# A change to a kernel

A Trainium2 kernel in raw Bass. Each change is traced through the code before it is run; then its result is given, and at the end why.

## The inputs

From the reference program:

~~~python
D_MODEL = 1024
BATCH = 1
SEQ = 512
DEPTH = 1
DEC_BATCH = 8
DEC_SEQ = 16
PAST_LEN = 512
CHUNK = 64
D_CONV = 1024
CONV_W = 3
N_RET_HEADS = 4
RET_DK = 256
RET_DV = 512
D_RET_QK = N_RET_HEADS * RET_DK
D_RET_V = N_RET_HEADS * RET_DV
D_FF = 2816
ROPE_BASE = 10000.0
LN_EPS = 1e-5
GN_EPS = 1e-6
ALPHA = (2 * DEPTH) ** 0.25
BETA = (8 * DEPTH) ** -0.25
SPLITS = (D_CONV, D_CONV, D_CONV, D_RET_QK, D_RET_QK, D_RET_V, D_RET_V, D_MODEL, D_MODEL)
D_IN = sum(SPLITS)
kernel_name = "hybrid_shortconv_retention_macaron_deepnorm_step"
_drawn_inputs = setup_inputs
def setup_inputs(seed: int = 0) -> dict:
    key = jax.random.key(seed)
    ks = jax.random.split(key, 24)
    f32 = jnp.float32
    def nrm(k, shape, scale):
        return jax.random.normal(k, shape, f32) * scale
    def gain(k):
        return 1.0 + nrm(k, (DEPTH, D_MODEL), 0.02)
    def bias(k):
        return nrm(k, (DEPTH, D_MODEL), 0.02)
    col_scale = jnp.concatenate([
        jnp.full((n,), BETA if i in (2, 5) else 1.0, f32) for i, n in enumerate(SPLITS)])
    return {
        "x_prompt": nrm(ks[0], (BATCH, SEQ, D_MODEL), 1.0),
        "x_sample": nrm(ks[1], (DEC_BATCH, DEC_SEQ, D_MODEL), 1.0),
        "cache_conv": nrm(ks[2], (DEPTH, DEC_BATCH, CONV_W - 1, D_CONV), 1.0),
        "state_ret": nrm(ks[3], (DEPTH, DEC_BATCH, N_RET_HEADS, RET_DK, RET_DV), 1.0),
        "ln1_g": gain(ks[4]),
        "ln1_b": bias(ks[5]),
        "ffn1_w_up": nrm(ks[6], (DEPTH, D_MODEL, 2 * D_FF), D_MODEL ** -0.5),
        "ffn1_w_down": nrm(ks[7], (DEPTH, D_FF, D_MODEL), BETA * D_FF ** -0.5),
        "w_in": nrm(ks[8], (DEPTH, D_MODEL, D_IN), D_MODEL ** -0.5) * col_scale,
        "conv_w": nrm(ks[9], (DEPTH, CONV_W, D_CONV), CONV_W ** -0.5),
        "w_conv_br": nrm(ks[10], (DEPTH, D_CONV, D_MODEL), BETA * D_CONV ** -0.5),
        "w_ret_br": nrm(ks[11], (DEPTH, D_RET_V, D_MODEL), BETA * D_RET_V ** -0.5),
        "w_out": nrm(ks[12], (DEPTH, D_MODEL, D_MODEL), BETA * D_MODEL ** -0.5),
        "ln2_g": gain(ks[13]),
        "ln2_b": bias(ks[14]),
        "ffn2_w_up": nrm(ks[15], (DEPTH, D_MODEL, 2 * D_FF), D_MODEL ** -0.5),
        "ffn2_w_down": nrm(ks[16], (DEPTH, D_FF, D_MODEL), BETA * D_FF ** -0.5),
        "ln3_g": gain(ks[17]),
        "ln3_b": bias(ks[18]),
    }
def setup_inputs(seed=0):
    import zlib
    import numpy as np
    out = dict(_drawn_inputs(seed))
    spreads = {}
    factors = {'ln2_g': 2.717, 'ln2_b': 2.836, 'ln3_g': 2.875, 'ln3_b': 2.903}
    for name, (base, spread) in spreads.items():
        noise = np.random.default_rng([zlib.crc32(name.encode()), seed]).standard_normal(out[name].shape)
        drawn = base * np.exp(spread * noise) if base else spread * noise
        out[name] = __import__('jax').numpy.asarray(drawn.astype(out[name].dtype))
    for name, factor in factors.items():
        out[name] = (out[name] * factor).astype(out[name].dtype)
    return out
~~~

## The kernel

This version passes the check below. Parts that the changes do not touch are left out, as marked.

~~~python
from contextlib import ExitStack
import concourse.bass as bass
import numpy as np
from concourse import mybir
D = 1024
NP, NS_, TS = 512, 8, 16
NT = NP + NS_ * TS
TT = NT // 128
PT = NP // 128
HALF = NT // 2
KT = D // 128
D_FF = 2816
# ... lines 13 to 15 left out
H, DK, DV = 4, 256, 512
# ... lines 17 to 32 left out
NQRAW = 2
HEAD_CHUNKS = 9
SWISH_TILES = 3
# ... lines 36 to 38 left out
HEAD_BANKS = 62
SPLIT = (FFN_CHUNKS + SPLIT_AT, CHUNKS - FFN_CHUNKS + SPLIT_AT)
PROJECTIONS = [(what, j) for j, more in enumerate((("s0", "s1", "gc1"), ("s2", "s3", "gr1"), ("s4", "gc2", "gr2"),
                                                 ("s5", "gc3")))
               for what in ("cc", "ch", "q", "k") + more + ("cb",)]
QUAD_COUNT = (QUADS, len(PROJECTIONS), QUADS)
QUAD_START = (0, QUADS, QUADS + len(PROJECTIONS))
QUAD_GROUP = (4, len(PROJECTIONS), 4)
PROJ = QUAD_START[1]
PROJ_BANKS = 2 * 4 + 3 * QUADS + 2 * TT * len(GROUPS) + 2 * TT + 2 * 4
HEADS_BANKS = PROJ_BANKS + 3 * len(PROJECTIONS) + 1 + 2 * 2 + 2 * KT
# ... lines 50 to 66 left out
    return PROJECTIONS[q][0] in ("q", "k") or is_gate(q) or is_swish(q)
# ... lines 68 to 72 left out
HT_S, HT_M, HT_Q, HT_K, HT_G, HT_W = 0, 512, 640, 768, 773, 776
# ... lines 74 to 80 left out
    def add(self, k=1):
        self.at += k
A11, S12, A12, S3, A22, S4 = range(6)
SLOT = {A11: 0, S12: 1, A12: 3, S3: 4, A22: 5, S4: 6}
def operand_order(stage):
    order = [(0, what) for what in range(6)]
    quads, group = QUAD_COUNT[stage], QUAD_GROUP[stage]
# ... lines 88 to 100 left out
def chain_order(stage):
    order = []
    quads, group = QUAD_COUNT[stage], QUAD_GROUP[stage]
# ... lines 104 to 133 left out
def build_layer(nc, a):
# ... lines 135 to 137 left out
    with ctx:
# ... lines 139 to 191 left out
        xin = Region(h_at).take("xin", [128, KT, NT])
        ct = [nc.alloc_sbuf_tensor_at(f"ct{n}", [128, 4, NT], f32, offset=at + 4 * HALF)
# ... lines 194 to 199 left out
        def result_tile(q):
            return ccbuf if PROJECTIONS[q][0] == "cc" else ctp[q % 2]
        hm = Region()
        cos, sin = hm.take("cos", [128, NT]), hm.take("sin", [128, NT])
        ht = hm.take("ht", [128, HT_W])
        state = hm.take("state", [128, 4, 2 * DV])
        og_at = hm.at
        qh, ql = hm.take("qh", [128, 2, NT], f32r), hm.take("ql", [128, 2, NT], f32r)
        kh, kl = hm.take("kh", [128, 2, NT], f32r), hm.take("kl", [128, 2, NT], f32r)
        om = Region(og_at)
        ogh, ogl = om.take("ogh", [128, 4, NT], f32r), om.take("ogl", [128, 4, NT], f32r)
        qx = hm.take("qx", [128, 2, 144])
        gate_r = Region(xh_at).take("gate_r", [128, KT, NT])
        mix = Region(xl_at).take("mix", [128, KT, NT])
# ... lines 214 to 224 left out
        sc = hm.take("sc", [128, 1424])
        rot = Region(rot_at).take("rot", [128, 2, NT])
        on = Region(hm.at).take("on", [128, 5, DV])
        qkr = Region(hm.at)
        q_raw, k_raw = qkr.take("q_raw", [128, 2, NT]), qkr.take("k_raw", [128, 2, NT])
        hm.level_with(vh_at)
        sch, scl = hm.take("sch", [128, 1280], f32r), hm.take("scl", [128, 1280], f32r)
        rope = Region(hm.at).take("rope", [128, 2, NT])
        sk = Region(og_at)
        k4 = [sk.take(n, [128, DK], f32r) for n in ("k4h", "k4l")]
        sv = Region(hm.at + 2 * 4 * NT)
        v4 = [sv.take(n, [128, DV], f32r) for n in ("v4h", "v4l")]
        sg = hm.take("sg", [128, 4, NT])
# ... lines 238 to 241 left out
        zh, zl = cm.take("zh", [128, KT, NT], f32r), cm.take("zl", [128, KT, NT], f32r)
# ... lines 243 to 259 left out
        psum_full, psum_free = sem("psum_full"), sem("psum_free")
        x_in = [sem(f"x_in{n}") for n in range(len(X_PIECES))]
        consts_in, z_in, ln_in, table_in, rope_in, cache_in = (
            sem(n) for n in ("consts_in", "z_in", "ln_in", "table_in", "rope_in", "cache_in"))
# ... lines 264 to 268 left out
        qk_in = sem("qk_in")
# ... lines 270 to 272 left out
        act_done = sem("act_done")
# ... lines 274 to 281 left out
        packed = sem("packed")
        keys_masked = sem("keys_masked")
        swish_sig_made, swish_made, swish_in, k4_made = (
            sem(n) for n in ("swish_sig_made", "swish_made", "swish_in", "k4_made"))
        conv_ready = sem("conv_ready")
        state_in = [sem(f"state_in{i}") for i in range(4)]
# ... lines 288 to 304 left out
            return v.rearrange("p m (h c) -> p (m h) c", h=2)
        def tiles_of(v):
            return v[:, :, :].rearrange("p (m h) c -> p m (h c)", h=2)
        def four(v):
# ... lines 309 to 314 stand in the diff
            return v.rearrange("p (a b) -> p a b", a=2)
        def one(v):
            return v.rearrange("p o k -> p (o k)")
        def gated_parts(n):
            dp, pt = (n // 2, n % 2) if n < 4 else (n - 4, None)
            dvs = slice(2 * dp, 2 * dp + 2)
            if n < 4:
# ... lines 322 to 324 left out
                return part(ogh), part(ogl), tmp, part(sg)
            at = 1024 if n == 4 else 0
            return (ogh[:, dvs, NP:NT], ogl[:, dvs, NP:NT],
                    ogt[:, at:at + 256].rearrange("p (k r) -> p k r", k=2), sg[:, dvs, NP:NT])
        U_V, U_K, U_SC, U_O0, U_OP, U_G, U_T = 0, 5, 10, 14, 15, 19, 21
        U_O1, U_SP, U_T5, U_S1A, U_OUT, U_S1B, U_S0 = 25, 26, 28, 30, 34, 38, 54
        assert U_S0 == U_S1B + 4 + 2 * KT - 4
        assert U_S0 + 8 == HEAD_BANKS
        @block.sync
        def _(sync):
            ck, qk = Count(), Count()
            def load(n):
                for _ in range(n):
                    c = ck.at
                    if c >= NSPL:
                        sync.wait_ge(chunk_used, c - NSPL + 1)
                    if c in SPLIT:
                        sync.dma_start(raw[:, c % NSPL, halves[0]], a["weights"][c][:, halves[0]]
                                       ).then_inc(raw_half[SPLIT.index(c)], 16)
                        sync.dma_start(raw[:, c % NSPL, halves[1]], a["weights"][c][:, halves[1]]
                                       ).then_inc(raw_loaded[c % NSPL], 16)
                    else:
                        sync.dma_start(raw[:, c % NSPL, :], a["weights"][c]).then_inc(raw_loaded[c % NSPL], 16)
                    ck.add()
            def load_quad(stage):
# ... lines 350 to 352 left out
                for part, what in ((0, S3), (1, A22)):
                    slot = 2 * (n % NQRAW) + part
                    if n >= NQRAW:
                        sync.wait_ge(quad_ready, operand(n - NQRAW, what))
                    sync.dma_start(qraw[:, slot, :], a["quads"][2 * n + part]).then_inc(quad_loaded[slot], 16)
# ... lines 358 to 362 left out
            def ffn(k):
                if k == 0:
                    load_x(0)
                load(1)
# ... lines 367 to 370 left out
                load(2)
                if k == 1:
                    sync.wait_ge(merged_ready, KT)
                    for slot in range(4):
                        sync.wait_ge(state_out[slot], 32 * H)
                load_quad(2 * k)
                load_quad(2 * k)
                load(3)
                for g in range(1, len(GROUPS)):
                    load(2)
                    load_quad(2 * k)
                    load(1)
                    for _ in range(3):
                        load_quad(2 * k)
                    load(1)
            def spill(q):
                if not is_spilled(q):
                    return
                what, j = PROJECTIONS[q]
# ... lines 390 to 393 left out
                elif is_swish(q):
                    sync.wait_ge(swish_made, swishes(q + 1))
                    (h0, m0), (h1, m1) = swish_tiles(int(what[1]))
                    dst = (a["swish"][h0, :, m0:m1 + 1, :] if h0 == h1 else
                           a["swish"][h0:h1 + 1, :, m0, :].rearrange("h p c -> p h c"))
# ... lines 399 to 402 left out
            def projections():
                load(3)
# ... lines 405 to 407 left out
                load(3)
                load_quad(1)
                load(1)
                sync.wait_ge(gate_made, 4)
                sync.dma_start(a["gate_c"][:, 0:2, :], yr[:, 0:2, :]).then_inc(gates_saved, 16)
                sync.dma_start(a["gate_r"][:, 0:2, :], yr[:, 2:4, :]).then_inc(gates_saved, 16)
# ... lines 414 to 433 stand in the diff
            for n in range(KT // 2):
                ms = slice(2 * n, 2 * n + 2)
                sync.dma_start(gate_r[:, ms, :], a["gate_r"][:, ms, :]).then_inc(gate_r_in[n], 16)
                sync.dma_start(mix[:, ms, :], a["mix"][:, ms, :]).then_inc(mix_in[n], 16)
                if n in (0, 2):
                    load(1)
            load(KT)
# ... lines 441 to 448 left out
        def _(pool):
# ... lines 450 to 463 left out
            def low():
# ... lines 465 to 468 left out
                if c in SPLIT:
# ... lines 470 to 472 left out
                    pool.tensor_tensor(wl[:, r, halves[0]], raw[:, r, halves[0]], wh[:, r, halves[0]].bitcast(f32),
                                       ALU.subtract).then_inc(low_half[n], 1)
                pool.wait_ge(raw_loaded[r], 16 * (c // NSPL + 1))
                pool.wait_ge(hi_loaded[r], 16 * (c // NSPL + 1 - len(range(r, FIRST_HI, NSPL))))
                pool.tensor_tensor(wl[:, r, part], raw[:, r, part], wh[:, r, part].bitcast(f32),
                                   ALU.subtract).then_inc(chunk_split, 1)
# ... lines 479 to 519 left out
            def projections():
# ... lines 521 to 531 left out
                for _ in range(len(PROJECTIONS) - 5):
# ... lines 533 to 535 left out
            for _ in range(KT - 1 + H * HEAD_CHUNKS + KT - 1):
# ... lines 537 to 545 left out
        def _(pe):
# ... lines 547 to 575 left out
            def unit(w_of, x_hi, x_lo, kts, x_wait=None):
                b = bank(2)
                for half in range(2):
# ... lines 579 to 584 left out
                    last.then_inc(psum_full, 1)
            def by_halves(own, w_ofs, x, kts, before_half, chunk_each=False, before_unit=None,
                          before_k=None):
                for half in range(2):
                    before_half(half)
                    c = slice(half * HALF, (half + 1) * HALF)
                    for u, w_of in enumerate(w_ofs):
# ... lines 592 to 598 left out
                        if half == 1:
                            last.then_inc(psum_full, 2)
# ... lines 601 to 615 left out
            def natural(n_chunks, l_hi, l_lo, before=None, ends_stage=False, led=None):
                b0 = bk.at - LEAD if led is not None else bk.at
                def product(s, k, t):
# ... lines 619 to 624 left out
                    if k == 2 * n_chunks - 1:
                        last.then_inc(psum_full, 1)
# ... lines 627 to 647 left out
            def last_down(led, h0, by_tile):
                b0 = bk.at - LEAD
                def product(s, half, k, t):
# ... lines 651 to 656 left out
                    if k == 3:
                        last.then_inc(psum_full, 1)
# ... lines 659 to 680 left out
            def first_down():
                slots, b0 = [], bk.at
                def product(n, t, k):
# ... lines 684 to 686 left out
                    if k == 1:
                        last.then_inc(psum_full, 1)
# ... lines 689 to 729 left out
            def quad(n):
# ... lines 731 to 756 left out
                product(w, SLOT[S4], b22, False).then_inc(psum_full, banks_of(n))
# ... lines 758 to 792 left out
            def to_T(pieces):
                kept = zr.at // TT * 2 * TT
                for t, q in pieces:
# ... lines 796 to 807 left out
                    last.then_inc(psum_full, 1)
# ... lines 809 to 843 left out
            def transposed(srcs, done=True):
# ... lines 845 to 850 left out
                last.then_inc(psum_full, 1)
# ... lines 852 to 854 left out
            def state_products(group, slots):
                for bb in slots:
# ... lines 857 to 862 left out
                    last.then_inc(psum_full, 2)
            def cross(group, i):
                b = bank()
                for bb in range(4):
                    pe.wait_ge(state_in[bb], i * 48 + 16 * (group + 1))
# ... lines 868 to 872 left out
                if group == 0:
                    pe.wait_ge(psum_free, bk(U_O0 - (U_O0 + 1)))
# ... lines 875 to 877 left out
                last.then_inc(psum_full, 1)
            def head(i):
# ... lines 880 to 884 left out
                for j in range(TT):
# ... lines 886 to 892 left out
                    if j != 3:
                        last.then_inc(psum_full, 1)
# ... lines 895 to 897 left out
                for t in range(PT):
# ... lines 899 to 903 left out
                    last.then_inc(psum_full, 1)
# ... lines 905 to 907 left out
                pe.wait_ge(psum_free, u0 + U_G)
# ... lines 909 to 913 left out
                for d in range(2):
# ... lines 915 to 919 left out
                    last.then_inc(psum_full, 1)
# ... lines 921 to 964 left out
        def _(act):
# ... lines 966 to 972 left out
            def full(n=1):
                b = bk.at % 8
                bk.add(n)
                act.wait_ge(psum_full, bk())
                return b
# ... lines 978 to 1003 left out
            def window(ffn):
# ... lines 1005 to 1017 left out
                b = full(2)
# ... lines 1019 to 1052 left out
            def quad(n):
# ... lines 1054 to 1078 left out
                full(banks_of(n))
# ... lines 1080 to 1099 left out
            def to_T(pieces):
                copied = []
                for t, q in pieces:
                    b = transposed_bank(full(), t, q)
# ... lines 1104 to 1125 left out
            first_hi_part(1)
            first_hi_part(2)
            ffn(0)
            act.wait_ge(chunk_split, FFN_CHUNKS - FIRST_HI)
# ... lines 1130 to 1141 stand in the diff
            def qk_load(i):
                for n, raw_tile in enumerate((q_raw, k_raw)):
                    act.dma_start(raw_tile[:, :, :], a["qk"][i, n]).then_inc(qk_in, 16)
            def unit_gate(out):
                b = full(2)
                nc.scalar.activation(two(out), pair(b), ACT.Sigmoid).then_inc(gate_made, 1)
            def projections():
# ... lines 1149 to 1158 left out
                for q in range(len(PROJECTIONS)):
# ... lines 1160 to 1165 left out
                for m in range(0, KT, 2):
# ... lines 1167 to 1169 left out
                    if m == 0:
                        act.dma_start(cos[:, :], a["cos"]).then_inc(rope_in, 16)
                        act.dma_start(sin[:, :], a["sin"]).then_inc(rope_in, 16)
                        table_load(0)
                        act.wait_ge(last_gates_saved, 16)
# ... lines 1175 to 1181 stand in the diff
                    act.wait_ge(merged_sum, m + 1)
                    copy(xh[:, m, :], yr[:, m, :]).then_inc(merged_hi, 1)
            def pack(out, n, part):
                for g in range(4):
                    copy(out[32 * n:32 * n + 32, g, :], part[32 * g:32 * g + 32, :].bitcast(f32)
                         ).then_inc(packed, 1)
            def masked_keys(group):
                for bb in range(4):
                    st = 4 * group + bb
                    copy(km[:, bb, :], kp[:, st // 2, :].bitcast(f32),
                         scale=odd_even[:, st % 2:st % 2 + 1]).then_inc(keys_masked, 1)
            def state_store(i, group, slots, use):
                for n, slot in enumerate(slots):
                    act.wait_ge(psum_free, bk(use + 2 * n + 2 - bk.at))
                    act.dma_start(dram_state("ret_sample", group, slot, i),
                                  state[:, slot, :].rearrange("p (k e) -> p k e", k=2)
                                  ).then_inc(state_out[slot], 16)
            def head(i):
                u0 = bk.at
                if i:
                    act.wait_ge(psum_free, bk())
                    table_load(i)
                    if i == 1:
                        act.dma_start(a["y_prompt"][0:ADDED * 128, :], a["ln3_b"].to_broadcast([ADDED * 128, D])
# ... lines 1206 to 1212 stand in the diff
                    result(copy(vh[:, t, :] if t < PT else v4[0][:, :], ps[:, b, :]))
                result(copy(vs[:, :], ps[:, b, :]))
                act.wait_ge(table_in, i * 16 + 16)
                if i:
                    act.wait_ge(sp_out, i * 16)
                for t in range(TT):
                    b = full()
                    result(copy(kd[:, t, :], ps[:, b, 0:DK], scale=ht[:, HT_K + t:HT_K + t + 1]))
# ... lines 1221 to 1239 stand in the diff
                gate(1)
                def gated_hi(n):
                    act.wait_ge(psum_free, bk(1))
                    hi, _, tmp, _ = gated_parts(n)
# ... lines 1244 to 1248 left out
                act.wait_ge(packed, i * 24 + 24)
# ... lines 1250 to 1255 left out
                act.dma_start(a["ret_prompt"][bass.ds(i, 1)].rearrange("o (k p) e -> p (o k) e", p=128),
                              sp[:, :, :]).then_inc(sp_out, 16)
                if i < H - 1:
                    qk_load(i + 1)
                act.wait_ge(psum_full, u0 + U_S1B + 4)
                masked_keys(0)
# ... lines 1262 to 1268 stand in the diff
                bk.add(u0 + HEAD_BANKS - bk.at)
            projections()
            for i in range(H):
                head(i)
# ... lines 1273 to 1278 left out
            act.wait_ge(sp_out, 16 * H)
# ... lines 1280 to 1305 left out
            act.wait_ge(sp_out, 16 * H)
            for slot in range(4):
                act.wait_ge(state_out[slot], 32 * H)
        @block.vector
        def _(dve):
            bk, ad, st, hr, zr, root, lo = (Count() for _ in range(7))
            V = nc.vector
            def step(ins):
                st.add()
                ins.then_inc(dve_step, 1)
            def after():
                dve.wait_ge(dve_step, st())
            def full(n=1):
                b = bk.at % 8
                bk.add(n)
                dve.wait_ge(psum_full, bk())
                return b
# ... lines 1323 to 1325 left out
            def tt(out, x, y, op):
                return V.tensor_tensor(out, x, y, op)
            def split(hi, lo, x):
                step(V.tensor_copy(hi, x))
                after()
                return tt(lo, x, hi.bitcast(f32), ALU.subtract)
            def quad_lo_part(n, what):
# ... lines 1333 to 1335 left out
                tt(quad_slot(wql, what), quad_source(n, what), quad_slot(wqh, what).bitcast(f32),
                   ALU.subtract).then_inc(quad_ready, 1)
# ... lines 1338 to 1347 left out
            def x_sums(stage):
                dve.wait_ge(psum_free, bk())
                b11, b12 = xin[:, 0:4, 0:HALF], xin[:, 0:4, HALF:NT]
                b21, b22 = xin[:, 4:8, 0:HALF], xin[:, 4:8, HALF:NT]
                n1, n2, t3, t4 = (four(t32[:, j, :]) for j in range(4))
                t0 = 4 * stage
                tt(n1, b11, b12, ALU.subtract).then_inc(t_summed, 1)
                tt(t3, b22, b12, ALU.subtract).then_inc(t_summed, 1)
                dve.wait_ge(t_summed, t0 + 1)
                V.scalar_tensor_tensor(out=n2, in0=n1, scalar=-1.0, in1=b22, op0=ALU.mult,
                                       op1=ALU.subtract).then_inc(t_summed, 1)
                dve.wait_ge(t_summed, t0 + 3)
                V.scalar_tensor_tensor(out=t4, in0=n2, scalar=-1.0, in1=b21, op0=ALU.mult,
                                       op1=ALU.subtract).then_inc(t_summed, 1)
            def x_lo_parts(stage, js=range(4)):
                dve.wait_ge(t_summed, 4 * stage + 4)
                for j, t in list(enumerate((0, 2, 1, 3)))[js[0]:js[-1] + 1]:
                    dve.wait_ge(t_hi, 4 * stage + j + 1)
                    tt(tl[:, t, :], t32[:, t, :], th[:, t, :].bitcast(f32), ALU.subtract).then_inc(t_ready, 1)
            def plain_tile(u):
                act_result()
                b = full(2)
                s = two(sig[:, :])
                tt(s, pair(b), s, ALU.mult).then_inc(psum_free, 2)
                dve.wait_ge(psum_free, bk())
                b = full(2)
                tt(two(h32[:, :]), pair(b), s, ALU.mult).then_inc(psum_free, 2)
# ... lines 1375 to 1377 left out
                tt(hl[:, u, :], h32[:, :], hh[:, u, :].bitcast(f32), ALU.subtract).then_inc(h_ready, 1)
            def h_lo_part(n):
# ... lines 1380 to 1383 left out
                tt(by_tile(hl[:, at:at + 2, :]), quad_tile(1), by_tile(h.bitcast(f32)),
                   ALU.subtract).then_inc(h_ready, 2)
# ... lines 1386 to 1389 left out
            def conv_prompt(j, m):
                u, y, c = tile(ccbuf, m), tile(cy, m), 2 * j + m
                after()
                dve.wait_ge(conv_made, j)
                step(V.tensor_scalar(y[:, 0:NP], u[:, 0:NP], conv_weight(2, c), None, ALU.mult))
                for n in (1, 0):
                    late = 2 - n
                    after()
                    step(V.scalar_tensor_tensor(out=y[:, late:NP], in0=u[:, 0:NP - late], scalar=conv_weight(n, c),
                                                in1=y[:, late:NP], op0=ALU.mult, op1=ALU.add))
            def conv_sample(j):
                def seqs(v, m):
                    return tile(v, m)[:, NP:NT].rearrange("p (s r) -> p s r", s=NS_)
                parts = [(seqs(ccbuf, m), seqs(cy, m), cache[:, 2 * j + m, :, :], 2 * j + m) for m in range(2)]
                after()
                for u, y, old, c in parts:
                    step(V.tensor_scalar(y, u, conv_weight(2, c), None, ALU.mult))
                for n in (1, 0):
                    late = 2 - n
                    after()
                    for u, y, old, c in parts:
                        step(V.scalar_tensor_tensor(out=y[:, :, late:TS], in0=u[:, :, 0:TS - late],
                                                    scalar=conv_weight(n, c), in1=y[:, :, late:TS],
                                                    op0=ALU.mult, op1=ALU.add))
                for n in (1, 0):
                    after()
                    for u, y, old, c in parts:
                        step(V.scalar_tensor_tensor(out=y[:, :, 0:2 - n], in0=old[:, :, n:2], scalar=conv_weight(n, c),
                                                    in1=y[:, :, 0:2 - n], op0=ALU.mult, op1=ALU.add))
                for m, (u, y, old, c) in enumerate(parts):
                    step(V.tensor_copy(cout[:, c, 0:1, :],
                                       tile(ccbuf, m)[:, NP - 2:NP].rearrange("p (o r) -> p o r", o=1)))
                    step(V.tensor_copy(cout[:, c, 1:1 + NS_, :], u[:, :, TS - 2:TS]))
            def after_projection(q):
                what, j = PROJECTIONS[q]
                c = result_tile(q)
                dve.wait_ge(psum_free, bk())
                if what == "ch":
                    step(tt(ccbuf[:, :, :], ccbuf[:, :, :], c[:, :, :], ALU.mult))
                if what in ("q", "k"):
                    conv_prompt(j, "qk".index(what))
# ... lines 1431 to 1437 stand in the diff
                    dve.wait_ge(gates_saved, 32)
                    tt(yr[:, 2 * j:2 * j + 2, :], tiles_of(c), tiles_of(cy),
                       ALU.mult).then_inc(conv_made, 1)
            def quad(n):
# ... lines 1442 to 1449 left out
                elif m % 2:
                    dve.wait_ge(sig_made, m // 2 + 1)
                    step(tt(quad_tile(0), quad_tile(0), quad_tile(1), ALU.mult))
# ... lines 1453 to 1457 left out
                if projects:
                    after()
                    if q and spills(q, q % 2):
                        dve.wait_ge(spilled[q % 2], 16 * spills(q, q % 2))
                elif m % 2:
                    after()
                elif m:
                    dve.wait_ge(h_summed, m // 2)
                tt(c[:, 3, :], pu[:, n % 2, 2, :], ps[:, w, 0:HALF], ALU.subtract).then_inc(c22_made, 1)
# ... lines 1467 to 1473 left out
                full(banks_of(n))
                dve.wait_ge(chain_copied, chained(n, P4))
                tt(c[:, 0:2, :], pu[:, n % 2, 0:2, :], ps[:, y:y + 2, 0:HALF], ALU.add).then_inc(psum_free, banks_of(n))
                if not projects and m % 2:
                    dve.wait_ge(psum_free, bk())
                    tt(quad_tile(1), quad_tile(0), quad_tile(1), ALU.mult).then_inc(h_summed, 1)
# ... lines 1480 to 1482 left out
                if ends and not projects:
                    h_lo_part(n)
                if not ends_stage_at(n, 2):
                    fourth_sum(n + 2)
# ... lines 1487 to 1492 stand in the diff
                second_sum(n)
                fourth_sum(n)
                x_lo_parts(1)
                dve.wait_ge(gate_made, 2)
# ... lines 1497 to 1504 left out
                for q in range(len(PROJECTIONS)):
                    quad(n + q)
                after_projection(len(PROJECTIONS) - 1)
                for k in range(KT):
                    dve.wait_ge(conv_hi, k + 1)
                    tt(zl[:, k, :], yr[:, k, :], zh[:, k, :].bitcast(f32), ALU.subtract).then_inc(conv_ready, 1)
                dve.wait_ge(gate_made, GATES)
                banks_freed(4)
                for m in range(KT):
                    if m % 2 == 0:
# ... lines 1515 to 1520 stand in the diff
                second_sum(n)
                fourth_sum(n)
                if k == 0:
# ... lines 1524 to 1549 left out
            def down(scale, half, tiles=range(TT), residual=z):
                for t in tiles:
                    b = full()
                    zt = cols(half, 512, z[:, t, :])
                    V.scalar_tensor_tensor(out=zt, in0=ps[:, b, :], scalar=scale, in1=cols(half, 512, residual[:, t, :]),
                                           op0=ALU.mult, op1=ALU.add).then_inc(psum_free, 1)
                dve.wait_ge(psum_free, bk())
            def ask_root(c0, c1, eps, per=None):
# ... lines 1558 to 1561 left out
                else:
                    V.tensor_scalar(rt[:, 0, c0:c1], var, per, eps, ALU.mult, ALU.add).then_inc(root_asked, 1)
# ... lines 1564 to 1566 left out
            def inv_of_root(c0, c1):
# ... lines 1568 to 1570 left out
                after()
                step(tt(t, inv, inv, ALU.mult))
                after()
                step(tt(t, t, rt[:, 0, c0:c1], ALU.mult))
                after()
                step(V.tensor_scalar(t, t, -0.5, 1.5, ALU.mult, ALU.add))
                after()
                step(tt(inv, inv, t, ALU.mult))
                after()
# ... lines 1580 to 1582 left out
            def inv_deviation(tiles):
                after()
                for t in tiles:
                    step(V.bn_aggr(mv[:, t, :], stats[:, t, :]))
                after()
                inv_root(tiles[0], tiles[-1] + 1, LN_EPS / ALPHA ** 2)
            def scale_and_shift(tiles):
                for t in tiles:
                    step(V.scalar_tensor_tensor(out=z[:, t, :], in0=z[:, t, :], scalar=mv[:, t, 0:1],
                                                in1=lng[:, :], op0=ALU.subtract, op1=ALU.mult))
                    after()
                    V.scalar_tensor_tensor(out=z[:, t, :], in0=z[:, t, :], scalar=rt[:, 2, t:t + 1],
                                           in1=lnb[:, :], op0=ALU.mult, op1=ALU.add).then_inc(z_ready, 1)
# ... lines 1596 to 1629 left out
            def last_norm(scale):
                early, b0 = range(EARLY), bk.at
                def summed(half, t):
                    full()
                    zt = cols(half, 512, z[:, t, :])
                    V.scalar_tensor_tensor(out=zt, in0=ps[:, (b0 + last_bank(t, half)) % 8, :], scalar=scale, in1=zt,
                                           op0=ALU.mult, op1=ALU.add,
                                           accum_out=stats[:, t, half:half + 1]).then_inc(psum_free, 1)
                def mean(t):
                    dve.wait_ge(psum_free, bk())
                    V.tensor_scalar(mv[:, t, 0:1], stats[:, t, 0:1], stats[:, t, 1:2], -1.0 / D,
                                    ALU.add, ALU.mult).then_inc(mean_made, 1)
                def with_gain(t):
                    dve.wait_ge(mean_made, t + 1)
                    step(V.scalar_tensor_tensor(out=y[:, t, :], in0=z[:, t, :], scalar=mv[:, t, 0:1],
                                                in1=lng[:, :], op0=ALU.add, op1=ALU.mult))
# ... lines 1646 to 1648 left out
                def scale_and_bias(t, halves):
                    for c in halves:
                        V.scalar_tensor_tensor(out=y[:, t, c], in0=y[:, t, c], scalar=rt[:, 2, t:t + 1],
                                               in1=lnb[:, c], op0=ALU.mult, op1=ALU.add).then_inc(y_done, 1)
# ... lines 1653 to 1679 left out
            def to_T(pieces):
                for t, q in pieces:
                    b = transposed_bank(full(), t, q)
                    act_result()
                    part = slice(4 * q, 4 * q + 4), slice(t * 128, (t + 1) * 128)
                    tt(xl[:, part[0], part[1]], ps[:, b, :].rearrange("p (a b) -> p a b", a=4),
                       xh[:, part[0], part[1]].bitcast(f32), ALU.subtract).then_inc(x_low, 1)
            def first_low_part(c, made, part=slice(0, D)):
                dve.wait_ge(first_hi, made)
                tt(wl[:, c % NSPL, part], raw[:, c % NSPL, part], wh[:, c % NSPL, part].bitcast(f32),
                   ALU.subtract).then_inc(first_low, 1)
            V.memset(ones[:, :].bitcast(f32), 1.0).then_inc(ones_made, 1)
            for n, (half, ks) in enumerate(X_PIECES):
                c, f = slice(half * HALF, (half + 1) * HALF), slice(ks[0], ks[-1] + 1)
                act_result()
                tt(xl[:, f, c], xin[:, f, c], xh[:, f, c].bitcast(f32), ALU.subtract).then_inc(x_ready, 1)
                if n == 0:
                    first_low_part(0, 1, slice(0, D // 2))
                    first_low_part(0, 2, slice(D // 2, D))
            first_low_part(1, 3)
            first_low_part(2, 4)
# ... lines 1701 to 1724 stand in the diff
            def signal_head():
                after()
                V.memset(rt[:, 3, 5:6], 0.0).then_inc(head_ready, 1)
            def gated(n):
                b = full()
                _, _, tmp, silu = gated_parts(n)
                if n < 4:
                    tt(tmp, ps[:, b, :].rearrange("p (t k r) -> p t k r", t=2, k=2), silu,
                       ALU.mult).then_inc(psum_free, 1)
                else:
                    tt(tmp.rearrange("p k (s r) -> p k s r", s=NS_),
                       ps[:, b, :].rearrange("p (k s r) -> p k s r", k=2, s=NS_)[:, :, :, 0:TS],
                       silu.rearrange("p k (s r) -> p k s r", s=NS_), ALU.mult).then_inc(psum_free, 1)
            def gated_lo(n):
                act_result()
                hi, lo, tmp, _ = gated_parts(n)
# ... lines 1741 to 1752 stand in the diff
                    b = full()
                    act_result(1 if t < PT else 2)
                    hi, lo = (vh[:, t, :], vl[:, t, :]) if t < PT else (v4[0][:, :], v4[1][:, :])
                    tt(lo, ps[:, b, :], hi.bitcast(f32), ALU.subtract).then_inc(psum_free, 1)
                bk.add(U_SC - U_K)
                def decayed(j, c0, n, at, more=0):
                    return tt(sc[:, SC0[j]:SC0[j] + n], ps[:, (u0 + U_SC + min(j, 3)) % 8, c0:c0 + n],
                              ht[:, at:at + n], ALU.mult)
                def scores_split(c0, c1):
                    step(V.tensor_copy(sch[:, c0:c1], sc[:, c0:c1]))
                    after()
                    return tt(scl[:, c0:c1], sc[:, c0:c1], sch[:, c0:c1].bitcast(f32), ALU.subtract)
                full()
                step(decayed(0, 0, NP, HT_S))
                full()
                step(decayed(1, 0, NP - 128, HT_S))
                act_result(TT)
                V.memset(mv[:, TT, 0:1], 0.0).then_inc(psum_free, TT)
                after()
                step(scores_split(0, SC0[2]))
                full()
                step(decayed(2, 0, 256, HT_S))
                full()
                step(decayed(3, 128, 128, HT_S))
                decayed(4, 384, 128, HT_M).then_inc(psum_free, 4)
                after()
                scores_split(SC0[2], SC0[4]).then_inc(head_ready, 1)
                for t in (PT, *range(PT)):
                    hi, lo = (knh[:, t, :], knl[:, t, :]) if t < PT else (k4[0][:, :], k4[1][:, :])
                    last = split(hi, lo, kd[:, t, :])
# ... lines 1783 to 1787 left out
                for c in range(5):
                    banks.append(full())
                    step(V.bn_stats(stats[:, c, 0:6], ps[:, banks[c], :]))
                after()
# ... lines 1792 to 1794 left out
                after()
# ... lines 1796 to 1798 left out
                for half in range(2):
                    act_result()
                    s, b = cols(half, HALF, sg[:, SWISH_TILES, :]), full()
                    tt(s, ps[:, b, 0:HALF], s, ALU.mult).then_inc(psum_free, 1)
                dve.wait_ge(swish_in, 16 * (i + 1))
# ... lines 1804 to 1807 left out
                after()
                gated(2)
                gated_lo(1)
                after()
                gated(3)
                b5 = full()
                step(V.bn_stats(stats[:, 5, 0:6], ps[:, b5, :]))
                gated_lo(2)
                after()
                V.memset(rt[:, 3, 5:6], 0.0)
                step(V.bn_aggr(mv[:, 5, :], stats[:, 5, 0:6]))
                after()
# ... lines 1820 to 1826 left out
                for d in range(2):
                    b = full()
# ... lines 1829 to 1834 left out
                def new_state(slots, loads):
                    for slot in slots:
                        dve.wait_ge(state_in[slot], i * 48 + 16 * loads)
                        for d in range(2):
                            b = full()
                            s = cols(d, DV, state[:, slot, :])
                            V.scalar_tensor_tensor(out=s, in0=s, scalar=ht[:, HT_G:HT_G + 1], in1=ps[:, b, :],
                                                   op0=ALU.mult, op1=ALU.add).then_inc(psum_free, 1)
                new_state((0, 1), 2)
                def branch(m):
                    b = full(2)
# ... lines 1846 to 1851 left out
                def merge(m):
# ... lines 1853 to 1856 left out
                    step(tt(yr[:, m, :], yr[:, m, :], gate_r[:, m, :], ALU.mult))
                    after()
                    tt(yr[:, m, :], yr[:, m, :], mix[:, m, :], ALU.add).then_inc(merged_sum, 1)
                def merge_lo(m):
                    dve.wait_ge(merged_hi, m + 1)
                    tt(xl[:, m, :], yr[:, m, :], xh[:, m, :].bitcast(f32), ALU.subtract).then_inc(merged_ready, 1)
# ... lines 1863 to 1868 left out
                if i < H - 1:
# ... lines 1870 to 1929 left out
    for what, j in PROJECTIONS:
# ... lines 1931 to 1980 left out
def kernel(x_prompt, x_sample, cache_conv, state_ret, ln1_g, ln1_b, ffn1_w_up, ffn1_w_down, w_in, conv_w,
# ... lines 1982 to 1988 left out
    cos, sin = rope_tables()
# ... lines 1990 to 2025 left out
~~~

## The check

Each version is built for the chip and then run in the instruction-level simulator with its race detector on. The run must end, and the outputs must be finite and agree with the reference within bounds. A version can fail by a data race, a semaphore race, a deadlock, NaN or inf, wrong values, a read of memory that it has not written, or a refusal by the build. The simulator fills memory that was never written with NaN and refuses most reads of bytes that still belong to an earlier tile.

## Change 1, to the kernel above

~~~diff
--- before.py
+++ after.py
@@ -309,6 +309,8 @@
             return v.rearrange("p (a b) -> p a b", a=4)
         def y_rows(t):
             return a["y_prompt"][t * 128:(t + 1) * 128, :] if t < PT else a["y_sample"]
+        def dram_state(t, group, slot, i):
+            return a[t][4 * group + slot, bass.ds(i, 1)].rearrange("o (k p) e -> p (o k) e", p=128)
         def pair(b):
             return ps[:, b:b + 2, 0:HALF]
         def two(v):
@@ -414,20 +416,30 @@
                 for q in range(1, len(PROJECTIONS)):
                     load_quad(1)
                     spill(q - 1)
-                load(1)
+                load(2)
                 sync.wait_ge(conv_ready, KT)
                 sync.wait_ge(gates_saved, 32)
                 for p in range(2):
                     sync.wait_ge(spilled[p], 16 * spills(len(PROJECTIONS), p))
                 for m in range(0, KT, 2):
                     sync.dma_start(yr[:, m:m + 2, :], a["gate_c"][:, m:m + 2, :]).then_inc(gate_c_in[m // 2], 16)
-                load(1)
                 sync.wait_ge(gate_made, GATES)
                 sync.dma_start(a["gate_r"][:, 6:8, :], tiles_of(ccbuf)).then_inc(last_gates_saved, 16)
                 load(KT - 3)
+            def head_loads(i):
+                load(HEAD_CHUNKS - 2)
+                sync.wait_ge(psum_full, HEADS_BANKS + i * HEAD_BANKS + U_O0 + 1)
+                for slot in range(4):
+                    sync.dma_start(state[:, slot, :].rearrange("p (k e) -> p k e", k=2),
+                                   dram_state("state_ret", 1, slot, i)).then_inc(state_in[slot], 16)
+                sync.wait_ge(packed, i * 24 + 12)
+                sync.dma_start(sg[:, 0:SWISH_TILES, :], a["swish"][i]).then_inc(swish_in, 16)
             ffn(0)
             projections()
-            load((H - 1) * HEAD_CHUNKS + 5 + 2)
+            for i in range(H - 1):
+                head_loads(i)
+                load(2)
+            head_loads(H - 1)
             sync.wait_ge(last_gates_saved, 16)
             sync.wait_ge(mix_saved, 16 * 4)
             sync.wait_ge(psum_full, HEADS_BANKS + (H - 1) * HEAD_BANKS + U_T)
@@ -1130,12 +1142,10 @@
             ln_load(1)
             roots_and_to_T()
             act.wait_ge(consts_in, 32)
-            def dram_state(t, group, slot, i):
-                return a[t][4 * group + slot, bass.ds(i, 1)].rearrange("o (k p) e -> p (o k) e", p=128)
-            def state_load(i, group):
+            def state_load(i):
                 for slot in range(4):
                     act.dma_start(state[:, slot, :].rearrange("p (k e) -> p k e", k=2),
-                                  dram_state("state_ret", group, slot, i)).then_inc(state_in[slot], 16)
+                                  dram_state("state_ret", 0, slot, i)).then_inc(state_in[slot], 16)
             def table_load(i):
                 act.dma_start(ht[:, :], one(a["tables"][bass.ds(i, 1)].rearrange("o p k -> p o k"))
                               ).then_inc(table_in, 16)
@@ -1175,7 +1185,7 @@
                         for p in range(2):
                             act.wait_ge(spilled[p], 16 * spills(len(PROJECTIONS), p))
                         qk_load(0)
-                        state_load(0, 0)
+                        state_load(0)
                         act.dma_start(a["conv_state"], cout[:, :, :, :]).then_inc(conv_out, 16)
             def merge_hi(ms):
                 for m in ms:
@@ -1206,7 +1216,7 @@
                                       ).then_inc(y_biased, 16)
                     for slot in range(4):
                         act.wait_ge(state_out[slot], i * 32)
-                    state_load(i, 0)
+                    state_load(i)
                 bk.add(U_V)
                 for t in range(TT):
                     b = full()
@@ -1221,19 +1231,15 @@
                 act.wait_ge(psum_free, u0 + U_K)
                 pack(vp, 0, v4[0])
                 pack(vp, 1, v4[1])
-                bk.add(U_O0 - U_SC)
-                full()
-                state_load(i, 1)
                 pack(vp, 2, v4[0])
-                act.wait_ge(packed, i * 24 + 12)
-                act.dma_start(sg[:, 0:SWISH_TILES, :], a["swish"][i]).then_inc(swish_in, 16)
                 act.wait_ge(k4_made, i + 1)
                 pack(kp, 0, k4[0])
                 roots(0, 5)
-                bk.add(U_G - U_OP)
+                bk.add(U_G - U_SC)
                 def gate(half):
                     b = full()
                     result(nc.scalar.activation(cols(half, HALF, sg[:, SWISH_TILES, :]), ps[:, b, 0:HALF], ACT.Sigmoid))
+                act.wait_ge(packed, i * 24 + 12)
                 gate(0)
                 pack(kp, 1, k4[0])
                 pack(kp, 2, k4[1])
@@ -1262,7 +1268,7 @@
                 state_store(i, 1, (2, 3), u0 + U_S1B)
                 for slot in range(4):
                     act.wait_ge(state_out[slot], i * 32 + 16)
-                state_load(i, 0)
+                state_load(i)
                 if i == H - 1:
                     merge_hi(range(4))
                 state_store(i, 0, range(4), u0 + U_S0)
@@ -1431,7 +1437,7 @@
                 if is_swish(q):
                     dve.wait_ge(swish_sig_made, swishes(q + 1))
                     tt(tiles_of(c), tiles_of(c), swish_sig, ALU.mult).then_inc(swish_made, 1)
-                if PROJECTIONS[min(q + 1, len(PROJECTIONS) - 1)][0] == "cb":
+                if what != "cb" and PROJECTIONS[q + 1][0] == "cb":
                     conv_sample(j)
                 if what == "cb":
                     after()
@@ -1487,6 +1493,24 @@
             def banks_freed(n):
                 bk.add(n)
                 V.memset(mv[:, TT, 0:1], 0.0).then_inc(psum_free, n)
+            def rotate(raw_tile):
+                after()
+                step(tt(rope[:, 0, :], raw_tile[:, 0, :], cos[:, :], ALU.mult))
+                step(tt(rope[:, 1, :], raw_tile[:, 0, :], sin[:, :], ALU.mult))
+                step(tt(rot[:, 0, :], raw_tile[:, 1, :], sin[:, :], ALU.mult))
+                step(tt(rot[:, 1, :], raw_tile[:, 1, :], cos[:, :], ALU.mult))
+                after()
+                step(tt(rot[:, 0, :], rope[:, 0, :], rot[:, 0, :], ALU.subtract))
+                step(tt(rot[:, 1, :], rope[:, 1, :], rot[:, 1, :], ALU.add))
+                after()
+            def rotate_query(i):
+                dve.wait_ge(qk_in, 32 * (i + 1))
+                rotate(q_raw)
+            def query(i):
+                step(split(qh[:, :, :], ql[:, :, :], rot[:, :, :]))
+                dve.wait_ge(table_in, i * 16 + 16)
+                for d in range(2):
+                    step(tt(qx[:, d, 0:128], rot[:, d, NP:NT], ht[:, HT_Q:HT_Q + 128], ALU.mult))
             def projections():
                 n = PROJ
                 x_sums(1)
@@ -1515,6 +1539,12 @@
                         dve.wait_ge(gate_c_in[m // 2], 16)
                     b = full(2)
                     tt(two(yr[:, m, :]), pair(b), two(yr[:, m, :]), ALU.mult).then_inc(psum_free, 2)
+                    if m == KT - 3:
+                        step(V.memset(qx[:, :, 128:144], 0.0))
+                        step(V.memset(sc[:, 1408:1424], 0.0))
+                        dve.wait_ge(rope_in, 32)
+                        rotate_query(0)
+                        query(0)
             def ffn(k):
                 n = QUAD_START[2 * k]
                 x_sums(2 * k)
@@ -1701,24 +1731,8 @@
             ffn(0)
             end_stage(1, 0.5 / ALPHA)
             projections()
-            step(V.memset(qx[:, :, 128:144], 0.0))
-            step(V.memset(sc[:, 1408:1424], 0.0))
             step(V.memset(vp[96:128, :, :].bitcast(f32), 0.0))
             step(V.memset(kp[96:128, :, :].bitcast(f32), 0.0))
-            dve.wait_ge(rope_in, 32)
-            def rotate(raw_tile):
-                after()
-                step(tt(rope[:, 0, :], raw_tile[:, 0, :], cos[:, :], ALU.mult))
-                step(tt(rope[:, 1, :], raw_tile[:, 0, :], sin[:, :], ALU.mult))
-                step(tt(rot[:, 0, :], raw_tile[:, 1, :], sin[:, :], ALU.mult))
-                step(tt(rot[:, 1, :], raw_tile[:, 1, :], cos[:, :], ALU.mult))
-                after()
-                step(tt(rot[:, 0, :], rope[:, 0, :], rot[:, 0, :], ALU.subtract))
-                step(tt(rot[:, 1, :], rope[:, 1, :], rot[:, 1, :], ALU.add))
-                after()
-            def rotate_query(i):
-                dve.wait_ge(qk_in, 32 * (i + 1))
-                rotate(q_raw)
             def normalise(b, c, out):
                 V.tensor_scalar(out, ps[:, b, :], mv[:, c, 0:1], rt[:, 2, c:c + 1],
                                 ALU.subtract, ALU.mult).then_inc(psum_free, 1)
@@ -1741,12 +1755,8 @@
                 step(tt(lo, tmp, hi.bitcast(f32), ALU.subtract))
             def head(i):
                 u0 = bk.at
-                if i == 0:
-                    rotate_query(i)
-                step(split(qh[:, :, :], ql[:, :, :], rot[:, :, :]))
-                dve.wait_ge(table_in, i * 16 + 16)
-                for d in range(2):
-                    step(tt(qx[:, d, 0:128], rot[:, d, NP:NT], ht[:, HT_Q:HT_Q + 128], ALU.mult))
+                if i:
+                    query(i)
                 rotate(k_raw)
                 split(kh[:, :, :], kl[:, :, :], rot[:, :, :]).then_inc(head_ready, 1)
                 for t in range(TT):
~~~

### Trace

1. The hunks in order.
   - `dram_state` becomes a shared helper.
   - In sync's `projections`, `load(1)`…`load(1)` becomes one `load(2)` ahead of the `conv_ready` wait. New `head_loads(i)` takes over the group 1 state loads (`state_in`) and the swish load (`sg` tiles 0 to 2, `swish_in`).
   - ACT: `state_load(i)` is fixed to group 0, at three call sites.
   - ACT `head`: one `full()`, the group 1 load and the swish load go. The wait on `packed` moves to just before `gate(0)`, and `bk.add(U_G - U_SC)` replaces two adds.
   - DVE: the `conv_sample` condition changes.
   - DVE: `rotate`, `rotate_query` and the new `query` are defined before `projections`.
   - DVE: at `m == KT - 3`, the `qx` and `sc` memsets and head 0's query work run early. `head` then calls `query(i)` only for i > 0.

2. Chunk counts. Sync's projections tail was 1 + 1 + 5 = 7 and is now 2 + 5 = 7. The heads loaded 3·9 + 7 = 34; now three trips give 7 + 2 each and the last gives 7, again 34. Chunk numbers reach the same slots in the same order.

3. Can the earlier second load in `load(2)` block? Its wait is `chunk_used >= c - NSPL + 1`. It now stands before the `gate_c` loads, which feed only the DVE multiply of the last KT units, after `gate_c_in`. The tail after the projections has banks `2 * 2` then `2 * KT`, so two gate units come first. Before any multiply frees a bank, the chunks needed belong to gate units or the first conv units. NSPL is not printed; the first phase splits chunks 0, 1 and 2 through `c % NSPL` slots, which points to at least 3. Nothing printed closes a cycle.

4. ACT's bank counter. Before: U_SC = 10, plus 4 gives 14, `full()` gives 15 = U_OP, plus 4 gives 19 = U_G. Now 10 + 9 = 19. The gate's `full()` still waits for u0 + 20, and its bank number is unchanged.

5. Group 1 state loads, head 0. Sync waits `HEADS_BANKS + 0 + 14 + 1`, the value the removed `full()` waited for. PE's `cross(0, i)` first waits `state_in[bb] >= i*48 + 16`, and its last product raises `psum_full` to that value. PE products complete in program order by the Trainium skill's TensorE page, so group 0 has landed and been read before sync overwrites `state`. For i = 2 the target is HEADS_BANKS + 139, and the group 0 load behind it raised `state_in` to 112.

6. Can `state_in` mix increments from two queues? Per head the values are 16 (ACT), 32 (sync), 48 (ACT). Sync's DMA is issued only after PE saw 16. ACT's reload waits `state_out >= i*32 + 16`, which follows stores of values `new_state((0, 1), 2)` and its twin produce after waiting for loads = 2, that is `i*48 + 32`. The next head's load waits `state_out >= i*32`. The DMA page's warning concerns two DMAs in flight on one semaphore; here one finishes before the next starts.

7. Does sync's blocking starve PE? Seven of the nine chunks are issued before the wait. The last head already ran with seven before its `U_T` wait (21), beyond U_O0, so seven cover PE up to U_O0 and the gate. The remaining two follow the swish load, which needs only ACT's first three packs. Those need `u0 + U_K` and DVE work of the head's first banks, not chunks 7 and 8. `cross(1)` at U_O1 = 25 needs group 1, which sync sends after U_O0. No cycle appears.

8. `sg` against its aliases. `v4h` starts at 8·NT = 5120 bytes into the region where `sg` starts, so 5120 to 7168; `v4l` is 7168 to 9216. `sg` tiles are 2560 bytes each: tile 2 is 5120 to 7680, tile 3 is 7680 to 10240. The swish load overwrites `v4h` and the start of `v4l`; `gate` overwrites the rest. Sync waits `packed >= i*24 + 12`. Packs now run vp0, vp1, vp2, kp0, so `kp0` may raise it to 16 before ACT's own wait. Could the wait be met by the wrong twelve? All increments come from ACT, whose queue is strict FIFO by the PSUM page, so value 12 means the three vp packs. ACT repeats that wait before `gate(0)`. `rope` fills tiles 0 and 1; `rotate(k_raw)` ends with `after()` before the `v4` low parts that the packs use.

9. Was anything else guarded by the removed `full()`? After it ACT runs vp2, kp0 and `roots`; vp0 and vp1 already ran without it. kp0 keeps its `k4_made` wait. `gate` has its own later `full()`.

10. `conv_sample`. The old `min` made q + 1 = q for the last "cb", so the call ran twice for that j. The new test short-circuits there, avoids the index past the end, and still runs once on the projection before each "cb". The product keeps `after()`. Values match.

11. Early query. At m = 5 DVE waits `rope_in >= 32`, `qk_in >= 32` and `table_in >= 16`. ACT issues all of them at its m == 0, after `last_gates_saved` and the spills, and sync raises that after `gate_made`, independent of the multiply at m = 5. The psum_free for m = 5 is issued first. PE can stall only on banks for later units, so no cycle follows. `rot` is then kept for `qx`, and head 0 calls `rotate(k_raw)` after `query`'s writes, through `after()`. `query(1)` onward uses `rot` from the later `rotate_query(i + 1)`, as before.

12. Is the memory free at m = 5? PE still reads `zh`, `zl` for m = 6 and 7. `cos`, `sin`, `ht`, `state` and `q_raw` are already DMA targets during these units, so those are clear. `qh` and `ql` start at og_at = 2560 + 2560 + 3104 + 16384 = 24608 from the region's base, between `state` and `q_raw`; `qx`, `sc`, `rope` and `rot` are also written. The base of `cm` and `rot_at` are left out, so this overlap cannot be formed. The `vp` and `kp` memsets stay after `projections()`. The open question is a possible race or overwrite here.

13. Operands. The moved vector instructions are unchanged, SBUF to SBUF, and the new DMAs are plain same-dtype copies from sync. All are legal, and nothing grows in space.

14. Weighing. No certain fault appears. The riskiest new access is the early write of `qh`, `ql` and `rope` while PE reads `zh`, `zl`; the printed lines do not show an overlap, and neighbours on both sides of `qh` already receive DMAs there. The new `state` load is closed by the `U_O0 + 1` wait and the `sg` load by `packed`. The forecast is that the version should pass, with a race at the early query as the main alternative.

Verdict before the run: it passes the check (chance of passing: 74 in 100).

### Result

The version passed the check. It also gave the right result on a Trainium2 chip.

## Why change 1 passed

A near version failed with a data race:

~~~text
RaceCondition: Single-core race (core 0)
WRITE(sg_108) without proper synchronization with prior op READ(v4l_107) which is Activation instruction #644, but this WRITE is only synchronized with Activation instructions through #639.
Prior Instruction I-15608 : ACT Activation out=[dt.float32r@vp_92_set+65536:[[2048, 32], [1, 512]]] in=[dt.float32@v4l_107_set:[[512, 32], [1, 512]], 0, 1, 0] func=ActivationFunctionType.Copy  update:S[packed]++1
Current Instruction I-15624 : ACT Activation wait:S[psum_full]>=280 out=[dt.float32@sg_108_set+1920:[[2560, 128], [1, 320]]] in=[dt.float32@ps_set+3584:[[4096, 128], [1, 320]], 0, 1, 0] func=ActivationFunctionType.Sigmoid  update:S[act_done]++1
~~~

From that version to this one:

~~~diff
--- before.py
+++ after.py
@@ -1240,4 +1240,5 @@
                     b = full()
                     result(nc.scalar.activation(cols(half, HALF, sg[:, SWISH_TILES, :]), ps[:, b, 0:HALF], ACT.Sigmoid))
+                act.wait_ge(packed, i * 24 + 12)
                 gate(0)
                 pack(kp, 1, k4[0])
~~~

It could most easily have broken at `gate(0)` on ACT. It writes half 0 of `sg` tile 3, bytes 7680 to 8960 of the shared region, and `v4l` lies at 7168 to 9216. `pack(vp, 1, v4[1])` reads `v4l` on the same engine. Before the change, ACT waited `packed >= i * 24 + 12` ahead of its swish load, and that wait also covered the gate. The load moved to sync with its own wait; the line `act.wait_ge(packed, i * 24 + 12)` before `gate(0)` keeps ACT's cover.

The near version lacked that line. Its message names exactly this pair: a Copy from `v4l` into `vp` at +65536 (partition 32, so pack 1), and a Sigmoid into `sg` at element 1920 (3 × 640, half 0 of tile 3). The Sigmoid waited only on `psum_full >= 280`, and the checker found it ordered with ACT through #639, not #644. The three `vp` packs make 12 increments, so the wait covers that Copy.

The deciding rule, from the message: on ScalarE, program order alone does not count as completion of an earlier read when a later instruction of that engine writes the same bytes. The Trainium skill's PSUM page calls ScalarE's queue strict FIFO, which the checker does not accept as this ordering. Whether the near version would harm a chip: not run.

The trace in hindsight. The forecast was right. Step 8 decided it: it laid `sg` over `v4h` and `v4l` and closed the gate with "ACT repeats that wait before `gate(0)`". Step 11 is false in "ACT issues all of them at its m == 0, after `last_gates_saved` and the spills": the `cos`, `sin` and `table_load(0)` transfers are issued before that wait, and only `qk_load(0)` among the three inputs follows it. Step 3 guessed NSPL and the chunk use of PE; step 6's twin of `new_state`, step 11's later `rotate_query` and step 12's region bases rested on left-out lines. The passes settle step 12's doubt about the early query for the checker, and step 3's about a hang; on the chip the result was right.

To carry over. When a DMA moves to another queue together with the wait in front of it, list what else on the old queue that wait ordered, including a later write over a buffer that the same engine read earlier.
